# Chunk-band attention regrouped from head pairs over 64-query chunks to single heads over 128-query blocks: bias table, scores, softmax and value product

A Trainium2 kernel in Tile, reviewed for correctness before it was run.

## The reference

~~~python
import jax, jax.numpy as jnp
from jax import lax
import numpy as np
import jax
import jax.numpy as jnp
D_MODEL = 1024
BATCH = 1
SEQ = 512
DEPTH = 2
CHUNK = 64
MEM_LEN = 256
SGU_BLOCK = 128
A_GROUPS = 4
A_WIDTH = D_MODEL // 2
A_GROUP_DIM = A_WIDTH // A_GROUPS
POOL_WINDOWS = (2, 4, 8, 16)
B_WIDTH = D_MODEL // 2
B_GROUP_DIM = B_WIDTH // len(POOL_WINDOWS)
C_WIDTH = D_MODEL
CONV_K = 3
XATTN_HEADS = 4
XATTN_HEAD_DIM = D_MODEL // XATTN_HEADS
D_FF = ((8 * D_MODEL // 3 + 127) // 128) * 128
FFN_CONV_K = 3
LN_EPS = 1e-5
DEEPNORM_ALPHA = (2 * DEPTH) ** 0.25
DEEPNORM_BETA = (8 * DEPTH) ** -0.25
N_EVEN = (DEPTH + 1) // 2
N_ODD = DEPTH // 2
def layer_norm(x, g, b):
    xf = x.astype(jnp.float32)
    mu = jnp.mean(xf, axis=-1, keepdims=True)
    var = jnp.mean(jnp.square(xf - mu), axis=-1, keepdims=True)
    y = (xf - mu) * lax.rsqrt(var + LN_EPS)
    return (y * g.astype(jnp.float32) + b.astype(jnp.float32)).astype(x.dtype)
def causal_dwconv(x, w):
    k, c = w.shape
    return lax.conv_general_dilated(
        x, w[:, None, :].astype(x.dtype), window_strides=(1,), padding=[(k - 1, 0)],
        dimension_numbers=('NWC', 'WIO', 'NWC'), feature_group_count=c)
def trailing_mean_minus_self(v, window):
    seq = v.shape[1]
    vf = v.astype(jnp.float32)
    cs = jnp.cumsum(vf, axis=1)
    lagged = jnp.pad(cs, ((0, 0), (window, 0), (0, 0)))[:, :seq]
    count = jnp.minimum(jnp.arange(1, seq + 1), window).astype(jnp.float32)
    mean = (cs - lagged) / count[None, :, None]
    return (mean - vf).astype(v.dtype)
def mixer_ab(x, w_in, ln_g, ln_b, w_s, b_s, pool_w, pool_scale, w_out):
    bsz, seq, _ = x.shape
    proj = x @ w_in
    uv = jax.nn.gelu(proj[..., :2 * A_WIDTH])
    u, v = uv[..., :A_WIDTH], uv[..., A_WIDTH:]
    v = layer_norm(v, ln_g, ln_b)
    chunk_id = jnp.arange(SGU_BLOCK) // CHUNK
    mask = chunk_id[None, :] <= chunk_id[:, None]
    w_m = jnp.where(mask[None], w_s, 0.0).astype(v.dtype)
    vb = v.reshape(bsz, seq // SGU_BLOCK, SGU_BLOCK, A_GROUPS, A_GROUP_DIM)
    sp = jnp.einsum('gij,bnjgc->bnigc', w_m, vb) + b_s.T[None, None, :, :, None]
    y_a = u * sp.reshape(bsz, seq, A_WIDTH)
    xb = proj[..., 2 * A_WIDTH:].reshape(bsz, seq, len(POOL_WINDOWS), B_GROUP_DIM)
    pooled = jnp.stack([trailing_mean_minus_self(xb[:, :, g], w)
                        for g, w in enumerate(POOL_WINDOWS)], axis=2)
    y_b = jnp.einsum('bsgc,gcd->bsgd', pooled, pool_w).reshape(bsz, seq, B_WIDTH) * pool_scale
    return jnp.concatenate([y_a, y_b], axis=-1) @ w_out
def mixer_c(x, w_in, conv_w, w_out):
    proj = x @ w_in
    gate_b, gate_c, h = jnp.split(proj, 3, axis=-1)
    y = gate_b * causal_dwconv(gate_c * h, conv_w)
    return y @ w_out
def cross_attend(x, mem, wq, wkv, wo):
    bsz, seq, d = x.shape
    q = (x @ wq).reshape(bsz, seq, XATTN_HEADS, XATTN_HEAD_DIM)
    kv = mem @ wkv
    k = kv[..., :d].reshape(bsz, -1, XATTN_HEADS, XATTN_HEAD_DIM)
    v = kv[..., d:].reshape(bsz, -1, XATTN_HEADS, XATTN_HEAD_DIM)
    scores = jnp.einsum('bshd,bmhd->bhsm', q.astype(jnp.float32), k.astype(jnp.float32))
    probs = jax.nn.softmax(scores * (XATTN_HEAD_DIM ** -0.5), axis=-1).astype(x.dtype)
    out = jnp.einsum('bhsm,bmhd->bshd', probs, v).reshape(bsz, seq, d)
    return out @ wo
def conv_ffn(x, w_up, conv_w, conv_b, w_down):
    up = x @ w_up
    a, g = up[..., :D_FF], up[..., D_FF:]
    g = causal_dwconv(g, conv_w) + conv_b
    return (jax.nn.gelu(g) * a) @ w_down
def _normal(k, shape, scale):
    return jax.random.normal(k, shape, jnp.float32) * scale
def first_inputs(seed: int = 0) -> dict:
    key = jax.random.key(seed)
    ks = iter(jax.random.split(key, 32))
    d = D_MODEL
    beta = DEEPNORM_BETA
    x = _normal(next(ks), (BATCH, SEQ, d), 1.0)
    mem = _normal(next(ks), (BATCH, MEM_LEN, d), 1.0)
    ab_w_in = _normal(next(ks), (N_EVEN, d, 2 * A_WIDTH + B_WIDTH), d ** -0.5)
    sgu_ln_g = 1.0 + _normal(next(ks), (N_EVEN, A_WIDTH), 0.05)
    sgu_ln_b = _normal(next(ks), (N_EVEN, A_WIDTH), 0.02)
    sgu_w = _normal(next(ks), (N_EVEN, A_GROUPS, SGU_BLOCK, SGU_BLOCK), SGU_BLOCK ** -0.5)
    sgu_b = 1.0 + _normal(next(ks), (N_EVEN, A_GROUPS, SGU_BLOCK), 0.1)
    pool_w = _normal(next(ks), (N_EVEN, len(POOL_WINDOWS), B_GROUP_DIM, B_GROUP_DIM), B_GROUP_DIM ** -0.5)
    pool_scale = 1.0 + _normal(next(ks), (N_EVEN, B_WIDTH), 0.1)
    ab_w_out = _normal(next(ks), (N_EVEN, A_WIDTH + B_WIDTH, d), (A_WIDTH + B_WIDTH) ** -0.5 * beta)
    c_w_in = _normal(next(ks), (N_ODD, d, 3 * C_WIDTH), d ** -0.5)
    c_conv_w = _normal(next(ks), (N_ODD, CONV_K, C_WIDTH), CONV_K ** -0.5)
    c_w_out = _normal(next(ks), (N_ODD, C_WIDTH, d), C_WIDTH ** -0.5 * beta)
    ln_mix_g = 1.0 + _normal(next(ks), (DEPTH, d), 0.05)
    ln_mix_b = _normal(next(ks), (DEPTH, d), 0.02)
    xa_wq = _normal(next(ks), (DEPTH, d, d), d ** -0.5)
    xa_wk = _normal(next(ks), (DEPTH, d, d), d ** -0.5)
    xa_wv = _normal(next(ks), (DEPTH, d, d), d ** -0.5 * beta)
    xa_wkv = jnp.concatenate([xa_wk, xa_wv], axis=-1)
    xa_wo = _normal(next(ks), (DEPTH, d, d), d ** -0.5 * beta)
    ln_xa_g = 1.0 + _normal(next(ks), (DEPTH, d), 0.05)
    ln_xa_b = _normal(next(ks), (DEPTH, d), 0.02)
    ffn_w_up = _normal(next(ks), (DEPTH, d, 2 * D_FF), d ** -0.5)
    ffn_conv_w = _normal(next(ks), (DEPTH, FFN_CONV_K, D_FF), FFN_CONV_K ** -0.5)
    ffn_conv_b = _normal(next(ks), (DEPTH, D_FF), 0.02)
    ffn_w_down = _normal(next(ks), (DEPTH, D_FF, d), D_FF ** -0.5 * beta)
    ln_ffn_g = 1.0 + _normal(next(ks), (DEPTH, d), 0.05)
    ln_ffn_b = _normal(next(ks), (DEPTH, d), 0.02)
    return {"x": x, "mem": mem, "ab_w_in": ab_w_in, "sgu_ln_g": sgu_ln_g, "sgu_ln_b": sgu_ln_b,
            "sgu_w": sgu_w, "sgu_b": sgu_b, "pool_w": pool_w, "pool_scale": pool_scale,
            "ab_w_out": ab_w_out, "c_w_in": c_w_in, "c_conv_w": c_conv_w, "c_w_out": c_w_out,
            "ln_mix_g": ln_mix_g, "ln_mix_b": ln_mix_b, "xa_wq": xa_wq, "xa_wkv": xa_wkv,
            "xa_wo": xa_wo, "ln_xa_g": ln_xa_g, "ln_xa_b": ln_xa_b, "ffn_w_up": ffn_w_up,
            "ffn_conv_w": ffn_conv_w, "ffn_conv_b": ffn_conv_b, "ffn_w_down": ffn_w_down,
            "ln_ffn_g": ln_ffn_g, "ln_ffn_b": ln_ffn_b}
def first_block(x, mem, ab_w_in, sgu_ln_g, sgu_ln_b, sgu_w, sgu_b, pool_w, pool_scale,
              ab_w_out, c_w_in, c_conv_w, c_w_out, ln_mix_g, ln_mix_b, xa_wq, xa_wkv,
              xa_wo, ln_xa_g, ln_xa_b, ffn_w_up, ffn_conv_w, ffn_conv_b, ffn_w_down,
              ln_ffn_g, ln_ffn_b):
    alpha = DEEPNORM_ALPHA
    for layer in range(DEPTH):
        j = layer // 2
        if layer % 2 == 0:
            mix = mixer_ab(x, ab_w_in[j], sgu_ln_g[j], sgu_ln_b[j], sgu_w[j], sgu_b[j],
                           pool_w[j], pool_scale[j], ab_w_out[j])
        else:
            mix = mixer_c(x, c_w_in[j], c_conv_w[j], c_w_out[j])
        x = layer_norm(alpha * x + mix, ln_mix_g[layer], ln_mix_b[layer])
        x = layer_norm(alpha * x + cross_attend(x, mem, xa_wq[layer], xa_wkv[layer], xa_wo[layer]),
                       ln_xa_g[layer], ln_xa_b[layer])
        x = layer_norm(alpha * x + conv_ffn(x, ffn_w_up[layer], ffn_conv_w[layer],
                                            ffn_conv_b[layer], ffn_w_down[layer]),
                       ln_ffn_g[layer], ln_ffn_b[layer])
    return x
DEPTH_2 = 1
HEAD_DIM = 64
D_RWKV = 512
D_ATT = 512
D_MIX = D_RWKV + D_ATT
N_RWKV_HEADS = D_RWKV // HEAD_DIM
N_ATT_HEADS = D_ATT // HEAD_DIM
LORA_W = 64
LORA_A = 64
N_LEFT_CHUNKS = 8
BAND = (N_LEFT_CHUNKS + 1) * CHUNK
REL_CLIP = 128
N_REL = CHUNK + REL_CLIP
RMS_EPS = 1e-6
GN_EPS = 64e-5
D_SHIFT = 4 * D_RWKV + LORA_W + LORA_A
D_IN = D_SHIFT + 4 * D_ATT
def rms_norm(x, g):
    x32 = x.astype(jnp.float32)
    y = x32 * lax.rsqrt(jnp.mean(x32 * x32, axis=-1, keepdims=True) + RMS_EPS)
    return y.astype(x.dtype) * g
def token_shift(p, mu):
    prev = jnp.pad(p, ((0, 0), (1, 0), (0, 0)))[:, :-1]
    return p + mu * (prev - p)
def rwkv7_step(state, inp):
    r_t, w_t, k_t, v_t, a_t, b_t = inp
    sa = jnp.einsum('bhij,bhj->bhi', state, a_t)
    state = state * w_t[:, :, None, :] + sa[..., None] * b_t[:, :, None, :] + v_t[..., None] * k_t[:, :, None, :]
    y = jnp.einsum('bhij,bhj->bhi', state, r_t)
    return state, y
def rwkv7_mix(ps, w0, w2, a0, a2, k_k, k_a, r_k, lnx_g, lnx_b):
    b_, s_, _ = ps.shape
    f32 = jnp.float32
    r, k, v, g, wd, ad = jnp.split(ps, [D_RWKV, 2 * D_RWKV, 3 * D_RWKV, 4 * D_RWKV, 4 * D_RWKV + LORA_W], axis=-1)
    w_log = -jax.nn.softplus(-(w0 + jnp.tanh(wd) @ w2).astype(f32)) - 0.5
    decay = jnp.exp(-jnp.exp(w_log))
    a = jax.nn.sigmoid((a0 + ad @ a2).astype(f32))
    heads = lambda t: t.astype(f32).reshape(b_, s_, N_RWKV_HEADS, HEAD_DIM)
    r, k, v, decay, a = heads(r), heads(k), heads(v), heads(decay), heads(a)
    kk = k * k_k.astype(f32).reshape(N_RWKV_HEADS, HEAD_DIM)
    kk = kk / jnp.maximum(jnp.sqrt(jnp.sum(kk * kk, axis=-1, keepdims=True)), 1e-12)
    k = k * (1.0 + (a - 1.0) * k_a.astype(f32).reshape(N_RWKV_HEADS, HEAD_DIM))
    seq_first = lambda t: jnp.moveaxis(t, 1, 0)
    state0 = jnp.zeros((b_, N_RWKV_HEADS, HEAD_DIM, HEAD_DIM), f32)
    _, y = lax.scan(rwkv7_step, state0, (seq_first(r), seq_first(decay), seq_first(k), seq_first(v), seq_first(-kk), seq_first(kk * a)))
    y = jnp.moveaxis(y, 0, 1)
    mean = jnp.mean(y, axis=-1, keepdims=True)
    yc = y - mean
    y = yc * lax.rsqrt(jnp.mean(yc * yc, axis=-1, keepdims=True) + GN_EPS)
    y = y.reshape(b_, s_, D_RWKV) * lnx_g.astype(f32) + lnx_b.astype(f32)
    bonus = jnp.sum(r * k * r_k.astype(f32), axis=-1, keepdims=True) * v
    y = y + bonus.reshape(b_, s_, D_RWKV)
    return y.astype(ps.dtype), g
def chunk_band_attention(q, k, v, q_g, k_g, rel_bias):
    b_, s_, _ = q.shape
    nc = s_ // CHUNK
    pad = N_LEFT_CHUNKS * CHUNK
    def heads(t):
        return t.reshape(b_, s_, N_ATT_HEADS, HEAD_DIM).transpose(0, 2, 1, 3)
    q = heads(rms_norm(q.reshape(b_, s_, N_ATT_HEADS, HEAD_DIM), q_g).reshape(b_, s_, D_ATT))
    k = heads(rms_norm(k.reshape(b_, s_, N_ATT_HEADS, HEAD_DIM), k_g).reshape(b_, s_, D_ATT))
    v = heads(v)
    qc = q.reshape(b_, N_ATT_HEADS, nc, CHUNK, HEAD_DIM)
    def band(t):
        tp = jnp.pad(t, ((0, 0), (0, 0), (pad, 0), (0, 0))).reshape(b_, N_ATT_HEADS, nc + N_LEFT_CHUNKS, CHUNK, HEAD_DIM)
        return jnp.concatenate([tp[:, :, i:i + nc] for i in range(N_LEFT_CHUNKS + 1)], axis=3)
    kb, vb = band(k), band(v)
    s = jnp.einsum('bhnqd,bhnkd->bhnqk', qc, kb).astype(jnp.float32) * (HEAD_DIM ** -0.5)
    dist = jnp.arange(CHUNK)[:, None] + pad - jnp.arange(BAND)[None, :]
    rel_idx = jnp.clip(dist, -(CHUNK - 1), REL_CLIP) + (CHUNK - 1)
    bias = rel_bias[:, rel_idx].astype(jnp.float32)
    valid = (jnp.arange(nc)[:, None] * CHUNK + jnp.arange(BAND)[None, :] - pad) >= 0
    s = s + bias[None, :, None]
    s = jnp.where(valid[None, None, :, None, :], s, -1e30)
    p = jax.nn.softmax(s, axis=-1).astype(v.dtype)
    o = jnp.einsum('bhnqk,bhnkd->bhnqd', p, vb)
    return o.reshape(b_, N_ATT_HEADS, s_, HEAD_DIM).transpose(0, 2, 1, 3).reshape(b_, s_, D_ATT)
def second_inputs(seed: int = 0) -> dict:
    key = jax.random.key(seed)
    ks = jax.random.split(key, 22)
    n = lambda i, shape: jax.random.normal(ks[i], shape, jnp.float32)
    L = DEPTH_2
    return {
        'x': n(0, (BATCH, SEQ, D_MODEL)),
        'c': n(1, (BATCH, D_MODEL)),
        'norm_g': 1.0 + 0.1 * n(2, (L, D_MODEL)),
        'w_ada': n(3, (L, D_MODEL, 3 * D_MODEL)) * (0.5 * D_MODEL ** -0.5),
        'b_ada': 0.02 * n(4, (L, 3 * D_MODEL)),
        'w_in': n(5, (L, D_MODEL, D_IN)) * (D_MODEL ** -0.5),
        'mu_shift': jax.random.uniform(ks[6], (L, D_SHIFT), jnp.float32),
        'w0': -1.0 + 0.5 * n(7, (L, D_RWKV)),
        'w2': n(8, (L, LORA_W, D_RWKV)) * (0.5 * LORA_W ** -0.5),
        'a0': 0.5 * n(9, (L, D_RWKV)),
        'a2': n(10, (L, LORA_A, D_RWKV)) * (0.5 * LORA_A ** -0.5),
        'k_k': 0.85 + 0.05 * n(11, (L, D_RWKV)),
        'k_a': 1.0 + 0.05 * n(12, (L, D_RWKV)),
        'r_k': 0.1 * n(13, (L, N_RWKV_HEADS, HEAD_DIM)),
        'lnx_g': 1.0 + 0.1 * n(14, (L, D_RWKV)),
        'lnx_b': 0.02 * n(15, (L, D_RWKV)),
        'q_norm_g': 1.0 + 0.1 * n(16, (L, HEAD_DIM)),
        'k_norm_g': 1.0 + 0.1 * n(17, (L, HEAD_DIM)),
        'rel_bias': 0.5 * n(18, (L, N_ATT_HEADS, N_REL)),
        'w_out': n(19, (L, D_MIX, D_MODEL)) * (D_MIX ** -0.5),
    }
def second_block(x, c, norm_g, w_ada, b_ada, w_in, mu_shift, w0, w2, a0, a2, k_k, k_a, r_k, lnx_g, lnx_b, q_norm_g, k_norm_g, rel_bias, w_out):
    c_act = jax.nn.silu(c)
    for l in range(DEPTH_2):
        mod = c_act @ w_ada[l] + b_ada[l]
        shift, scale, gate = jnp.split(mod, 3, axis=-1)
        h = rms_norm(x, norm_g[l]) * (1.0 + scale[:, None, :]) + shift[:, None, :]
        proj = h @ w_in[l]
        ps = token_shift(proj[..., :D_SHIFT], mu_shift[l])
        pa = proj[..., D_SHIFT:]
        y_r, g_r = rwkv7_mix(ps, w0[l], w2[l], a0[l], a2[l], k_k[l], k_a[l], r_k[l], lnx_g[l], lnx_b[l])
        q, ka, va, g_a = jnp.split(pa, 4, axis=-1)
        y_a = chunk_band_attention(q, ka, va, q_norm_g[l], k_norm_g[l], rel_bias[l])
        y = jnp.concatenate([y_r * jax.nn.silu(g_r), y_a * jax.nn.silu(g_a)], axis=-1)
        x = x + gate[:, None, :] * (y @ w_out[l])
    return x
def setup_inputs(seed=0):
    out = dict(first_inputs(seed))
    for name, value in second_inputs(seed + 1).items():
        if name != "x":
            out[name + "_2"] = value
    return out
def reference(
    x, mem, ab_w_in, sgu_ln_g, sgu_ln_b, sgu_w, sgu_b, pool_w, pool_scale, ab_w_out, c_w_in,
    c_conv_w, c_w_out, ln_mix_g, ln_mix_b, xa_wq, xa_wkv, xa_wo, ln_xa_g, ln_xa_b, ffn_w_up,
    ffn_conv_w, ffn_conv_b, ffn_w_down, ln_ffn_g, ln_ffn_b, c_2, norm_g_2, w_ada_2, b_ada_2,
    w_in_2, mu_shift_2, w0_2, w2_2, a0_2, a2_2, k_k_2, k_a_2, r_k_2, lnx_g_2, lnx_b_2,
    q_norm_g_2, k_norm_g_2, rel_bias_2, w_out_2,
):
    x = first_block(
        x, mem, ab_w_in, sgu_ln_g, sgu_ln_b, sgu_w, sgu_b, pool_w, pool_scale, ab_w_out, c_w_in,
        c_conv_w, c_w_out, ln_mix_g, ln_mix_b, xa_wq, xa_wkv, xa_wo, ln_xa_g, ln_xa_b, ffn_w_up,
        ffn_conv_w, ffn_conv_b, ffn_w_down, ln_ffn_g, ln_ffn_b,
    )
    return second_block(
        x, c_2, norm_g_2, w_ada_2, b_ada_2, w_in_2, mu_shift_2, w0_2, w2_2, a0_2, a2_2, k_k_2,
        k_a_2, r_k_2, lnx_g_2, lnx_b_2, q_norm_g_2, k_norm_g_2, rel_bias_2, w_out_2,
    )
_drawn_inputs = setup_inputs
def setup_inputs(seed=0):
    import zlib
    import numpy as np
    out = dict(_drawn_inputs(seed))
    spreads = {}
    factors = {'sgu_ln_g': 7.416,
     'sgu_ln_b': 8.0,
     'sgu_b': 2.964,
     'ffn_conv_b': 8.0,
     'b_ada_2': 4.616,
     'w2_2': 5.457,
     'k_k_2': 39.01,
     'k_a_2': 6.187,
     'lnx_g_2': 4.535,
     'lnx_b_2': 26.996,
     'q_norm_g_2': 8.0,
     'k_norm_g_2': 8.0,
     'rel_bias_2': 6.832}
    for name, (base, spread) in spreads.items():
        noise = np.random.default_rng([zlib.crc32(name.encode()), seed]).standard_normal(out[name].shape)
        drawn = base * np.exp(spread * noise) if base else spread * noise
        out[name] = jnp.asarray(drawn.astype(out[name].dtype))
    for name, factor in factors.items():
        out[name] = (out[name] * factor).astype(out[name].dtype)
    return out
~~~

## The kernel before

This version passed the check below.

Parts that the change does not touch are left out, as marked.

~~~python
from contextlib import ExitStack
import numpy as np
import concourse.bass as bass
import concourse.tile as tile
from concourse import mybir
F32 = mybir.dt.float32
F32R = mybir.dt.float32r
BF16 = mybir.dt.bfloat16
AF = mybir.ActivationFunctionType
ALU = mybir.AluOpType
AX = mybir.AxisListType
P = 128
S = 512
D = 1024
KT = D // P
MEM = 256
DFF = 2816
NF = DFF // P
CHUNKS = ((0, 8), (8, 16), (16, 22))
ALPHA = 4.0 ** 0.25
LN_EPS = 1e-5
RMS_EPS = 1e-6
GN_EPS = 64e-5
EPS = (LN_EPS, RMS_EPS, GN_EPS, 0.0)
ALL = slice(0, S)
HALVES = (slice(0, 256), slice(256, 512))
FIRST, LAST = 6, 6
DIRECT = (1, 1)
DEFER = 1
QAT = 4
LAG = 1
DVE_ADD = ()
RK = 6
RING = ("mm", "mm", "pv", "ch", "ch", "ch")
HP = 300
FILL = (1.12, 3, 1.5, 4, 2.08, 4.16, 23.8, 9, 4.2, 0.4, 4)
DVE_SUB = (0, 2, 5)
OPEN = (16, 0, 4, 8, 1)
STAG = 0
LASTD = 6
KS = (0, 1, 2, 3, 4, 5)
NPART = 4
NORM = "aaaavvvv"
ORDER = (
    (0, "r5"), (0, "r9"),
    (1, "r2"), (1, "r10"), (1, "v0"), (1, "r6"),
    (2, "r7"), (2, "r3"), (2, "r11"),
    (3, "q17"), (3, "q21"),
    (4, "v1"), (4, "q18"), (4, "q22"), (4, "q19"), (4, "q23"), (4, "g0"), (4, "g1"), (4, "g2"),
    (5, "p0"), (5, "q20+a0"), (5, "p1"), (5, "q24+a1+p2"), (5, "g3"),
    (6, "a2+p3"), (6, "g4"), (6, "g5"), (6, "g6"), (6, "g7"), (6, "y4"), (6, "a3"),
    (7, "y5"), (7, "o0"), (7, "y6"), (7, "y7"),
)
def f32(ap):
    return ap.bitcast(F32)
def fm(v):
    return np.asarray(v).reshape(-1, P).T
VECS = {}
VEC_COLS = 0
CST = {}
CST_COLS = 0
def _reg(table, start, items):
    for name, n in items:
        table[name] = (start, n)
        start += n
    return start
VEC_COLS = _reg(VECS, 0, [
    ("ln_mix_g", 16), ("ln_mix_b", 16), ("ln_xa_g", 16), ("ln_xa_b", 16), ("ln_ffn_g", 16), ("ln_ffn_b", 16),
    ("pool_scale", 4), ("c_conv_w", 24), ("ffn_conv_w", 132), ("ffn_conv_b", 44),
    ("c_2", 8), ("norm_g_2", 8), ("b_ada_2", 24), ("mu_shift_2", 17), ("w0_2", 4), ("a0_2", 4), ("k_k_2", 4),
    ("k_a_2", 4), ("r_k_2", 4), ("lnx_g_2", 4), ("lnx_b_2", 4), ("q_norm_g_2", 1), ("k_norm_g_2", 1),
])
CST_COLS = _reg(CST, 0, [("ident", 128), ("ones_d", 128), ("ones_h", 128), ("mask1", 128), ("invc", 16), ("eyes", 32)])
def pack_vecs(i):
    cols = []
    for name, n in VECS_SRC:
        v = i[name]
        if name in ("q_norm_g_2", "k_norm_g_2"):
            v = np.concatenate([v, v])
        cols.append(fm(v))
    return np.concatenate(cols, axis=1)
VECS_SRC = [(n, c) for n, (s, c) in VECS.items()]
def constants():
    c = np.zeros((P, CST_COLS), np.float32)
    def put(name, v):
        s, n = CST[name]
        c[:, s : s + n] = v
    put("ident", np.eye(P))
    put("ones_d", np.full((P, P), 1.0 / D))
    h = np.arange(P) // 64
    put("ones_h", (h[:, None] == h[None]) / 64.0)
    r = np.arange(64)
    put("mask1", np.tile(np.concatenate([r[:, None] < r, r[:, None] <= r], axis=1), (2, 1)))
    put("eyes", np.tile(np.eye(32), (4, 1)))
    put("invc", np.broadcast_to(1.0 / np.arange(1, 17), (P, 16)))
    return c
def stationary(w, k0=0, k1=None):
    w = np.asarray(w)[k0:k1]
    k, m = w.shape
    return np.ascontiguousarray(
        w.reshape(k // P, P, m // P, P).transpose(2, 1, 0, 3).reshape(m // P, P, k // P * P))
def moving(w):
    w = np.asarray(w)
    k, n = w.shape
    return np.ascontiguousarray(
        w.reshape(k // 256, 2, P, n // 512, 512).transpose(3, 0, 2, 1, 4).reshape(n // 512 * (k // 256), P, 1024))
def layout(i):
    i = {k: np.asarray(v) for k, v in i.items()}
    a = {}
    a["cst"] = constants()
    a["vec"] = pack_vecs(i)
    a["xT"] = np.ascontiguousarray(i["x"][0].T).reshape(KT, P, S)
    a["memT"] = np.ascontiguousarray(i["mem"][0].T.reshape(4, 2, P, MEM).transpose(0, 2, 1, 3))
    w = i["ab_w_in"][0]
    a["ab_u"] = stationary(w[:, :512])
    a["ab_v"] = moving(w[:, 512:1024])
    a["ab_x"] = stationary(w[:, 1024:])
    a["ab_o"] = stationary(i["ab_w_out"][0])
    a["sgu_row"] = np.ascontiguousarray(
        np.concatenate([i["sgu_ln_g"][0], i["sgu_ln_b"][0], i["sgu_b"][0].reshape(-1)])[None])
    a["sgu_wT"] = np.ascontiguousarray(i["sgu_w"][0].transpose(2, 0, 1))
    a["pool_w"] = np.ascontiguousarray(i["pool_w"][0].transpose(1, 0, 2).reshape(P, 512))
    a["c_in"] = stationary(i["c_w_in"][0])
    a["c_o"] = stationary(i["c_w_out"][0])
    for l in range(2):
        a[f"xq{l}"] = stationary(i["xa_wq"][l])
        a[f"xk{l}"] = stationary(i["xa_wkv"][l][:, :D])
        a[f"xv{l}"] = moving(i["xa_wkv"][l][:, D:])
        a[f"xo{l}"] = stationary(i["xa_wo"][l])
        a[f"up{l}"] = stationary(i["ffn_w_up"][l])
        for c, (f0, f1) in enumerate(CHUNKS):
            a[f"dn{l}{c}"] = stationary(i["ffn_w_down"][l], f0 * P, f1 * P)
    a["ada"] = np.ascontiguousarray(i["w_ada_2"][0].reshape(KT, P, 3, D).transpose(0, 2, 1, 3))
    w = i["w_in_2"][0]
    a["in_r"] = stationary(w[:, :2688 + 512])
    a["in_va"] = moving(w[:, 3200:3712])
    a["in_ga"] = stationary(w[:, 3712:])
    a["lora"] = np.ascontiguousarray(np.concatenate([i["w2_2"][0], i["a2_2"][0]]))
    idx = np.clip(np.arange(64)[:, None] - np.arange(S)[None] + 448, -63, 128) + 63
    a["rb"] = np.ascontiguousarray(i["rel_bias_2"][0][:, idx]).reshape(4, P, S)
    a["out"] = stationary(i["w_out_2"][0])
    return a
class Prog:
    def __init__(self, ctx, tc, a):
        self.tc, self.nc, self.a = tc, tc.nc, a
        e = ctx.enter_context
        self.const = e(tc.tile_pool(name="const", bufs=1))
        self.dram = e(tc.tile_pool(name="dram", bufs=1, space=bass.MemoryType.DRAM))
        self.keep = e(tc.tile_pool(name="keep", bufs=1))
        self.n = self.n0 = self.nw = self.nb = 0
        self.first_block, self.ahead, self.pending = True, [], []
        nc = self.nc
        self.cst = self.const.tile([P, CST_COLS], F32, tag="cst", name="cst")
        self.vec = self.const.tile([P, VEC_COLS], F32, tag="vec", name="vec")
        self.eps = self.const.tile([P, 4], F32, tag="eps", name="eps")
        for n, e in enumerate(EPS):
            nc.vector.memset(self.eps[:, n : n + 1], e)
        self.one = self.const.tile([P, 1], F32, tag="one", name="one")
        nc.vector.memset(self.one, 1.0)
        self.warm = self.const.tile([P, 1], F32, tag="warm", name="warm")
        nc.scalar.copy(self.warm, self.one)
        self.ident = self.c("ident")
    def c(self, name):
        s, n = CST[name]
        return self.cst[:, s : s + n]
    def v(self, name, col):
        s, n = VECS[name]
        return self.vec[:, s + col : s + col + 1]
    def t(self, tag, shape, dt, bufs):
        self.n += 1
        return self.pool.tile(shape, dt, tag=tag, name=f"{tag}_{self.n}", bufs=bufs)
    def tmp(self):
        return self.t("t2", [P, S], F32, self.bufs["t2"])
    def xh(self):
        self.n += 1
        return self.keep.tile([P, 2, S], F32R, tag="xh", name=f"xh_{self.n}", bufs=8)
    def hd(self):
        return self.t("hd", [P, 2, S], F32R, self.bufs["hd"])
    def bank(self, tag="mm"):
        self.n += 1
        if self.first_block:
            if tag == "mm":
                tag = RING[self.nb % 6]
                self.nb += 1
            else:
                tag = "at"
        return self.psum.tile([P, 512], F32, tag=tag, name=f"{tag}_{self.n}", bufs=self.banks[tag])
    def split(self, t, src, n=None, eng=None):
# ... lines 189 to 192 left out
        return t
    def split_scaled(self, t, src, scale):
        self.nc.scalar.activation(t[:, 0, :], src, AF.Copy, scale=scale)
        self.nc.vector.scalar_tensor_tensor(out=t[:, 1, :], in0=src, scalar=scale, in1=f32(t[:, 0, :]),
                                            op0=ALU.mult, op1=ALU.subtract)
        return t
# ... lines 199 to 214 left out
    def pre_step(self, at):
        nc = self.nc
        if self.todo:
            key = self.todo.pop(0)
            t = self.t("vt", [P, 2, D], F32, 2)
            nc.gpsimd.tensor_copy(t[:, 1, 0:1], at[:, 0:1])
            nc.gpsimd.dma_start(out=t[:, 1, :], in_=self.a[key[0]][key[1]])
            self.due2.append((key, t))
        if len(self.due2) > 1 or not self.todo:
            for key, t in self.due2[:1]:
# ... lines 225 to 229 left out
                d = self.prep[key] = self.dram.tile([P, 2, D], F32, tag=name, name=name)
# ... lines 231 to 237 left out
    def raw(self):
# ... lines 239 to 243 left out
        return self.keep.tile([P, 1024], F32, tag="raw", name=f"raw_{self.n}", bufs=2)
    def wtile(self):
# ... lines 246 to 249 left out
        return self.keep.tile([P, 2, 1024], F32R, tag="w", name=f"w_{self.n}", bufs=4)
    def mm3(self, out, a, b, start, stop):
        (ah, al), (bh, bl) = a, b
        mm = self.nc.tensor.matmul
        mm(out, lhsT=ah, rhs=bh, start=start, stop=False)
        mm(out, lhsT=ah, rhs=bl, start=False, stop=False)
        mm(out, lhsT=al, rhs=bh, start=False, stop=stop)
    def lin(self, src, ms, xs, epi, n=S, first=0, last=0):
# ... lines 258 to 270 left out
        for m, w, ps in zip(ms, ws, banks):
            block(m, w, ps[:, HALVES[1]], HALVES[1])
        due = list(zip(ms, banks))
        for m in ms[first : len(ms) - last]:
            w = self.ahead.pop(0) if self.ahead else self.piece(self.a[src][m], nk * P)
            ps = self.bank()
            block(m, w, ps[:, :n], slice(0, n))
            if m >= 1:
                self.some()
            due.append((m, ps))
            while len(due) > LAG:
                epi(*due.pop(0), ALL)
        for d in due:
            epi(*d, ALL)
        ms = ms[len(ms) - last :]
# ... lines 286 to 323 left out
    def rsqrt(self, y, t, v, eps):
        nc = self.nc
        nc.scalar.activation(y, v, AF.Abs_reciprocal_sqrt, bias=self.eps[:, eps : eps + 1])
        nc.scalar.activation(t, y, AF.Square)
        nc.vector.scalar_tensor_tensor(out=t, in0=v, scalar=EPS[eps], in1=t, op0=ALU.add, op1=ALU.mult)
        nc.vector.tensor_scalar(out=t, in0=t, scalar1=-0.5, scalar2=1.5, op0=ALU.mult, op1=ALU.add)
        nc.vector.tensor_tensor(out=y, in0=y, in1=t, op=ALU.mult)
    def res_begin(self, g, b, layer, split=True):
        self.sz, self.sq = self.tmp(), self.tmp()
        self.norm = (g, b, layer, split)
        self.xs = [self.xh() for _ in range(KT)]
    def res_stat(self, m, ts):
# ... lines 336 to 344 left out
        if m < KT - direct:
            eng = nc.vector if ts.start and m in DVE_ADD else nc.gpsimd
            eng.tensor_tensor(out=sz, in0=self.x[0][:, ts] if m == 1 else sz, in1=z, op=ALU.add)
            eng.tensor_tensor(out=sq, in0=sq, in1=q, op=ALU.add)
        if m == KT - max(direct, 1):
            self.direct = [(sz, sq)]
        if m >= KT - direct:
            self.direct.append((z, q))
    def res_epi(self, m, ps, ts):
        x = self.x[m][:, ts]
        self.nc.vector.scalar_tensor_tensor(out=x, in0=x, scalar=ALPHA, in1=ps, op0=ALU.mult, op1=ALU.add)
        self.res_stat(m, ts)
    def ln_half(self, ts, stats):
# ... lines 358 to 360 left out
        for j in range(2):
            for i, s in enumerate(stats):
                nc.tensor.matmul(ps[:, 256 * j : 256 * j + 256], lhsT=self.c("ones_d"), rhs=s[j],
                                 start=i == 0, stop=i == len(stats) - 1)
        self.sqs = []
# ... lines 366 to 370 left out
        self.rsqrt(rs, t, vr, 0)
        yield True
        for k in range(KT):
            x = self.x[k][:, ts]
# ... lines 375 to 377 left out
            if split:
                hi, lo = self.xs[k][:, 0, ts], self.xs[k][:, 1, ts]
                nc.scalar.activation(hi, x, AF.Identity, bias=bk)
                nc.vector.scalar_tensor_tensor(out=lo, in0=x, scalar=bk, in1=f32(hi), op0=ALU.add, op1=ALU.subtract)
            else:
                if k % 2 == 0:
                    two = self.t("kt", [P, D], F32, 4)
                    self.sqs += [two[:, :S], two[:, S:]]
                nc.scalar.activation(self.sqs[k][:, :256], x, AF.Square, bias=bk)
            if k % 2:
                yield True
        if split:
            for k in range(KT):
# ... lines 391 to 395 left out
    def mixer_ab(self, xs):
# ... lines 397 to 461 left out
        self.lin("ab_o", range(8), ya + yb, self.res_epi, last=LAST)
    def conv3(self, dst, src, taps, bias=None):
        nc = self.nc
        if bias is None:
# ... lines 466 to 621 left out
    def ada_begin(self):
        nc = self.nc
        self.xd = self.dram.tile([KT, P, S], F32, tag="xd", name="xd")
        self.acc = [self.t("vt", [P, 2 * D], F32, 2) for _ in range(2)]
        self.cact = self.const.tile([P, KT], F32, tag="cact", name="cact")
        s, n = VECS["c_2"]
        nc.scalar.activation(self.cact, self.vec[:, s : s + n], AF.Silu)
        self.ada_at, self.ada_due = 0, []
    def ada_step(self, f, at):
        nc = self.nc
        if self.ada_due:
# ... lines 633 to 649 left out
    def ada_end(self):
        nc = self.nc
        part = self.const.tile([P, 96], F32, tag="part", name="part")
# ... lines 653 to 662 left out
        self.mod = self.const.tile([P, 24], F32, tag="mod", name="mod")
        nc.vector.tensor_tensor(out=self.mod, in0=ps[:, :24], in1=self.vec[:, s : s + n], op=ALU.add)
        s, n = VECS["norm_g_2"]
        self.hg = self.const.tile([P, KT], F32, tag="hg", name="hg")
# ... lines 667 to 699 left out
    def begin2(self):
        nc = self.nc
        self.mu1 = self.const.tile([P, 17], F32, tag="mu1", name="mu1")
# ... lines 703 to 705 left out
        self.ka1 = self.const.tile([P, 4], F32, tag="ka1", name="ka1")
# ... lines 707 to 709 left out
        self.hw0, self.ha0 = (self.const.tile([P, 4], F32, tag=n, name=n) for n in ("hw0", "ha0"))
# ... lines 711 to 713 left out
        self.qg = self.const.tile([P, 1], F32, tag="qg", name="qg")
        nc.vector.tensor_scalar(out=self.qg, in0=self.v("q_norm_g_2", 0), scalar1=0.125, scalar2=None, op0=ALU.mult)
        self.reset = self.pool.tile([P, S], BF16, tag="reset", name="reset")
# ... lines 717 to 783 left out
    def lin_g(self, src, m, xs, epi, ks=range(KT)):
# ... lines 785 to 792 left out
        yield 0.65
    def rt(self):
        return self.t("rt", [P, S], F32, 6)
    def c5(self):
        return self.t("c5", [P, 1280], F32, 2)
    def ysplit(self, tag):
# ... lines 799 to 804 left out
    def rwkv_pair(self, j):
# ... lines 806 to 844 left out
        ar = self.big("ar").rearrange("p (c b t) -> p c b t", c=8, b=2)
        bk = self.c5()[:, :1024].rearrange("p (c b t) -> p c b t", c=8, b=2)
        nc.vector.scalar_tensor_tensor(out=ar[:, :, 0, :], in0=ch(kk), scalar=-1.0, in1=ch(sg), op0=ALU.mult, op1=ALU.mult)
        nc.gpsimd.tensor_tensor(out=ar[:, :, 1, :], in0=ch(r), in1=ch(pt), op=ALU.mult)
        nc.gpsimd.tensor_tensor(out=kk, in0=kk, in1=av, op=ALU.mult)
        for hh in range(2):
            hs = slice(64 * hh, 64 * hh + 64)
            nc.vector.tensor_tensor(out=bk[hs, :, hh, :], in0=ch(kk)[hs], in1=ch(c)[hs], op=ALU.mult)
            nc.gpsimd.tensor_tensor(out=bk[hs, :, 1 - hh, :], in0=ch(k)[hs], in1=ch(c)[hs], op=ALU.mult)
        pc = self.pc4[:, 8 * j : 8 * j + 8]
        nc.vector.tensor_copy(pc, ch(pt)[:, :, 63])
        sav = self.sav4[:, 1024 * j : 1024 * j + 1024].rearrange("p (c t) -> p c t", c=8)
        for c4 in range(2):
            self.fill(FILL[2])
            pv = self.bank("ch")
            for c1 in range(4):
                cc = c4 * 4 + c1
                o = slice(c1 * P, c1 * P + P)
                if cc:
                    self.tr(pv[:, o], v[:, cc * 64 - 64 : cc * 64 + 64])
                else:
                    self.tr(pv[0:64, o], v[:, 448:512])
                    self.mm(pv[64:128, 0:64], lhsT=v[:, 0:64], rhs=self.ident[:, 0:64], start=True, stop=True)
            s4 = slice(c4 * 4, c4 * 4 + 4)
            pv = pv.rearrange("p (c t) -> p c t", c=4)
            nc.vector.tensor_copy(sav[64:128, s4, 0:64], pv[64:128, :, 0:64])
            if c4 == 0:
                nc.vector.tensor_copy(sav[0:64, 0:3, 64:128], pv[0:64, 1:4, 64:128])
                nc.vector.tensor_copy(sav[0:64, 7, 64:128], pv[0:64, 0, 64:128])
            else:
                nc.vector.tensor_copy(sav[0:64, 3:7, 64:128], pv[0:64, :, 64:128])
        m1 = self.mk1[:, j % 2]
        m2 = self.big("mk").rearrange("p (h c t) -> p h c t", h=2, c=8)
        masks = [self.c("mask1")[:, o : o + 64].unsqueeze(1).to_broadcast([P, 4, 64]) for o in (0, 64)]
        self.fill(FILL[3])
        for c4 in range(2):
            s4 = slice(c4 * 4, c4 * 4 + 4)
            pss = [self.bank(t) for t in ("ch", "at")]
            for c1 in range(4):
                cc = c4 * 4 + c1
                for hh in (1, 0):
                    hs = slice(64 * hh, 64 * hh + 64)
                    self.mm(pss[hh][:, c1 * P : c1 * P + P], lhsT=bk[hs, cc].rearrange("p b t -> p (b t)"),
                            rhs=ar[hs, cc].rearrange("p b t -> p (b t)"), start=True, stop=True)
            for hh in range(2):
                ps = pss[hh].rearrange("p (c t) -> p c t", c=4)
                for t, mask, o in ((m1, masks[0], 0), (m2, masks[1], 64)):
                    nc.vector.tensor_tensor(out=t[:, hh, s4, :], in0=ps[:, :, o : o + 64], in1=mask, op=ALU.mult)
# ... lines 893 to 913 left out
        for cc in range(8):
            for hh in range(2):
                o, v = slice(64 * hh, 64 * hh + 64), slice(64 - 64 * hh, 128 - 64 * hh)
                self.mm(ps[o, cc * 64 : cc * 64 + 64], lhsT=m1[v, hh, cc, :], rhs=sav[v, cc, o], start=True, stop=True)
        nc.scalar.copy(y, ps)
        return dict(j=j, ar=ar, mk=m2, bh=bh, sav=sav, pc=pc, y=y)
    def rwkv_invert(self, prs):
        nc = self.nc
        nb, tb, tm = self.c5()[:, :1024], self.c5()[:, :1024], self.rt()
        nc.gpsimd.dma_start(out=nb, in_=self.dn.rearrange("b n s t -> (b n) (s t)"))
        nb = nb.rearrange("p (s t) -> p s t", s=32)
# ... lines 925 to 927 left out
        for s in range(31, 0, -1):
            w = 32 - s
            o = tm[:, : s * w].rearrange("p (s t) -> p s t", s=s)
            nc.vector.tensor_tensor(out=o, in0=nb[:, 0:s, s : s + 1].to_broadcast([P, s, w]),
                                    in1=tbv[:, s : s + 1, s:].to_broadcast([P, s, w]), op=ALU.mult)
            nc.vector.tensor_tensor(out=tbv[:, 0:s, s:], in0=tbv[:, 0:s, s:], in1=o, op=ALU.add)
            self.fill(FILL[6] / 31)
        nc.gpsimd.dma_start(out=self.dt.rearrange("b n s t -> (b n) (s t)"), in_=tb)
        tt = self.mk1.rearrange("p a h c t -> p (a h c) t")
        td = self.c5()[:, :1024]
        tq = [self.rt() for _ in range(2)]
        nc.vector.memset(tt[32:64, :, 0:32], 0.0)
        nc.vector.memset(tt[96:128, :, 0:32], 0.0)
# ... lines 941 to 951 left out
        for v in range(2):
# ... lines 953 to 955 left out
            for g in range(16):
                c = slice(32 * g, 32 * g + 32)
                for o, q, hh in heads:
                    self.mm(ps[q, c], lhsT=prs[2 * v + g // 8]["sav"][o, g % 8, 64 * hh : 64 * hh + 32], rhs=tq[v][o, c],
                            start=True, stop=True)
            for o, q, hh in heads:
                nc.scalar.copy(tq[v][q, :], ps[q, :])
            self.fill(FILL[8])
        for v in range(2):
            ps = self.bank("ch")
            for g in range(16):
                c = slice(32 * g, 32 * g + 32)
                for o, q, hh in heads:
                    self.mm(ps[o, c], lhsT=tq[v][q, c], rhs=tt[q, 16 * v + g, 32:64], start=True, stop=True)
            for o, q, hh in heads:
                nc.scalar.copy(tt[o, 16 * v : 16 * v + 16, 32:64], ps[o, :].rearrange("p (n t) -> p n t", t=32))
            self.fill(FILL[8])
        return tt
    def t2dram(self, shape):
        self.n += 1
        return self.dram.tile(shape, F32, tag=f"d{self.n}", name=f"d{self.n}")
    def rwkv_chain(self, prs, tt):
# ... lines 978 to 983 left out
        def steps():
            st = None
            for cc in range(8):
# ... lines 987 to 989 left out
                if cc:
                    for i, pr in enumerate(prs):
                        for o in heads:
                            self.mm(ab[o, col(i)], lhsT=pr["ar"][o, cc, 0, :], rhs=st[o, i, :], start=True, stop=True)
                    nc.vector.tensor_tensor(out=rs, in0=rs, in1=four(ab[:, :256]), op=ALU.add)
                    for i, pr in enumerate(prs):
                        for o in heads:
                            self.mm(ps[o, col(i)], lhsT=st[o, i, :], rhs=pr["ar"][o, cc, 1, :], start=i == 0, stop=False)
                    if cc < 7:
                        nc.vector.tensor_tensor(out=st, in0=st, in1=pc4[:, :, cc : cc + 1].to_broadcast([P, 4, 64]),
                                                op=ALU.mult)
                    yield
                for i in range(4):
                    for o in heads:
                        self.mm(ab[o, col(i, 1)], lhsT=tt[o, 8 * i + cc, :], rhs=y4[o, i, cc, :], start=True, stop=True)
                nc.scalar.copy(sav4[0:64, :, cc, 0:64], four(ab[0:64, 256:]))
                nc.vector.tensor_copy(sav4[64:128, :, cc, 64:128], four(ab[64:128, 256:]))
                yield
                if cc < 7:
                    for i, pr in enumerate(prs):
                        for o in heads:
                            self.mm(ps[o, col(i, 1)], lhsT=pr["bh"][:, cc, o], rhs=sav4[:, i, cc, o], start=i + cc == 0, stop=False)
                for i, pr in enumerate(prs):
                    for hh, o in enumerate(heads):
                        self.mm(ps[o, col(i)], lhsT=sav4[:, i, cc, o], rhs=pr["mk"][:, hh, cc, :], start=False, stop=i == 3)
                if cc < 7:
                    sn = self.t("st", [P, 256], F32, 2).rearrange("p (i t) -> p i t", i=4)
                    if cc == 0:
                        nc.vector.tensor_copy(sn, four(ps[:, 256:]))
                    else:
                        nc.vector.tensor_tensor(out=sn, in0=st, in1=four(ps[:, 256:]), op=ALU.add)
                    st = sn
                nc.scalar.copy(rs, four(ps[:, :256]))
                yield
        def line(i, pr):
            y, j = pr["y"], pr["j"]
            self.mile = 6
            self.need(self.gs, (j,))
# ... lines 1028 to 1031 left out
            ps = self.bank("ch")
            self.mm(ps, lhsT=self.c("ones_h"), rhs=y, start=True, stop=True)
            nc.vector.tensor_tensor(out=y, in0=y, in1=ps, op=ALU.subtract)
            nc.scalar.activation(q, y, AF.Square)
            yield FILL[10]
            ps = self.bank("ch")
            self.mm(ps, lhsT=self.c("ones_h"), rhs=q, start=True, stop=True)
            self.rsqrt(q, t, ps, 2)
            nc.vector.scalar_tensor_tensor(out=y, in0=y, scalar=self.v("lnx_g_2", j), in1=q, op0=ALU.mult, op1=ALU.mult)
            nc.vector.tensor_tensor(out=y, in0=y, in1=bg[:, :S], op=ALU.add)
            nc.vector.scalar_tensor_tensor(out=y, in0=y, scalar=0.5, in1=bg[:, S:], op0=ALU.mult, op1=ALU.mult)
            self.ys[j] = self.split(ys, y)
            yield FILL[10]
        for _ in steps():
            self.fill(4 * FILL[9])
        lines = [line(i, pr) for i, pr in enumerate(prs)]
        n = 0
        while any(lines):
            for i, g in enumerate(lines):
                if g and n >= i * STAG:
                    us = next(g, None)
                    if us is None:
                        lines[i] = None
                    else:
                        self.fill(us)
            n += 1
    def att_v(self, half, xs):
        self.va += [self.t("va", [P, S], F32, 4) for _ in range(2)]
        banks = [self.bank() for _ in range(2)]
        for jj in range(4):
            w = self.ready("in_va", jj)
            for kk in range(2):
                k = 2 * jj + kk
                cs = slice(kk * 512, kk * 512 + 512)
                for s in range(2):
                    ss = slice((half * 2 + s) * P, (half * 2 + s) * P + P)
                    self.mm3(banks[s], (xs[k][:, 0, ss], xs[k][:, 1, ss]), (w[:, 0, cs], w[:, 1, cs]), k == 0, k == 7)
                    if k < 7:
                        yield 0.65
        for s in range(2):
            self.nc.scalar.copy(self.va[half * 2 + s], banks[s])
        yield 1.3
    def att_epi(self, m, ps):
        nc = self.nc
        t = self.qk[m] = self.t("rk", [P, S], F32, RK)
        q, u = self.tmp(), self.tmp()
        nc.scalar.copy(t, ps)
        nc.scalar.activation(u, ps, AF.Square)
        def norm():
            pn = self.bank("at")
            nc.tensor.matmul(pn, lhsT=self.c("ones_h"), rhs=u, start=True, stop=True)
            self.rsqrt(q, u, pn, 1)
            g = self.qg if m < 21 else self.v("k_norm_g_2", 0)
            nc.vector.scalar_tensor_tensor(out=t, in0=t, scalar=g, in1=q, op0=ALU.mult, op1=ALU.mult)
        self.after(2, norm)
    def att_probs(self, j):
        nc = self.nc
        q, k = self.qk[17 + j], self.qk[21 + j]
        while self.later:
            self.tick()
        if not self.probs:
            pb = [self.c5() for _ in range(2)]
            for i in range(4):
                nc.gpsimd.memset(pb[0][:, P * (i * (i + 1) // 2) + i * P + 64 :][:, :64], 0.0)
            self.probs = [t[:, P * (i * (i + 1) // 2) :][:, : i * P + P] for i in range(4) for t in pb]
        bias = self.rt()
        nc.gpsimd.dma_start(out=bias, in_=self.a["rb"][j])
        for c in range(8):
            w = (c + 1) * 64
            ps = self.bank("at")
            for hh in range(2):
                hs = slice(64 * hh, 64 * hh + 64)
                nc.tensor.matmul(ps[hs, :w], lhsT=q[hs, c * 64 : c * 64 + 64], rhs=k[hs, :w], start=True, stop=True)
            pr = self.probs[c][:, :w]
            sm = self.t("sm", [P, 4], F32, 4)
            nc.vector.tensor_tensor_reduce(out=pr, in0=ps[:, :w], in1=bias[:, S - w :], scale=1.0, scalar=-3e38,
                                           op0=ALU.add, op1=ALU.max, accum_out=sm[:, 3:4])
            nc.vector.tensor_scalar(out=sm[:, 0:1], in0=sm[:, 3:4], scalar1=-1.0, scalar2=None, op0=ALU.mult)
            nc.scalar.activation(pr, pr, AF.Exp, bias=sm[:, 0:1], accum_out=sm[:, 1:2])
            nc.vector.reciprocal(sm[:, 2:3], sm[:, 1:2])
            if NORM[c] == "a":
                nc.scalar.mul(pr, pr, sm[:, 2:3])
            else:
                (nc.vector if NORM[c] == "v" else nc.gpsimd).tensor_scalar(out=pr, in0=pr, scalar1=sm[:, 2:3], scalar2=None,
                                                                           op0=ALU.mult)
            yield 0.11 * (c + 1)
    def att_out(self, j):
        nc = self.nc
        pv = self.bank("pv")
        due = None
        def out(kt, c0, pt, n):
            pt = pt[:, : n * P].rearrange("p (c h t) -> p c h t", h=2, t=64)
            for hh in range(2):
                nc.tensor.matmul(pv[64 * hh : 64 * hh + 64, c0 * 64 : (c0 + n) * 64],
                                 lhsT=self.va[kt][:, j * P + 64 * hh : j * P + 64 * hh + 64], rhs=pt[:, :, hh, :],
                                 start=kt == 0, stop=(c0 + n, kt) in ((4, 1), (8, 3)))
        for kt, c0, n in ((0, 0, 4), (1, 2, 2), (0, 4, 4), (1, 4, 4), (2, 4, 4), (3, 6, 2)):
            tp = self.bank("at")
            for i in range(n):
                nc.tensor.transpose(tp[:, i * P : i * P + P], self.probs[c0 + i][:, kt * P : kt * P + P], self.ident)
            pt = self.rt()
            nc.vector.tensor_copy(pt[:, : n * P], tp[:, : n * P])
            if due:
                out(*due)
            due = kt, c0, pt, n
            yield 0.25 * n
        out(*due)
        self.ya = self.rt() if j < 3 else self.big("bh")[:, :S]
        nc.scalar.copy(self.ya, pv)
        if j < 3:
            nc.gpsimd.dma_start(out=self.yd[4 + j], in_=self.ya)
        yield 0.5
    def gate_epi(self, n):
        def epi(m, ps):
            t, u = self.tmp(), self.tmp()
            x = self.shift(m, ps, t) if n < 4 else ps
            self.nc.scalar.activation(u, x, AF.Tanh, scale=0.5)
            self.nc.vector.scalar_tensor_tensor(out=t, in0=u, scalar=1.0, in1=x, op0=ALU.add, op1=ALU.mult)
            self.nc.gpsimd.dma_start(out=self.gd[n], in_=t)
            self.gs[n] = True
        return epi
    def gated(self, n):
        nc = self.nc
        t = self.rt()
        nc.scalar.dma_start(out=t, in_=self.gd[n])
        if n < 7:
            y = self.rt()
            nc.scalar.dma_start(out=y, in_=self.yd[n])
        else:
            y = self.ya
        nc.vector.scalar_tensor_tensor(out=t, in0=t, scalar=0.5, in1=y, op0=ALU.mult, op1=ALU.mult)
        self.ys[n] = self.split(self.xh(), t)
        yield 0.1
    def out_begin(self):
        nc = self.nc
        self.res = [self.big("mk").rearrange("p (a t) -> p a t", a=2) for _ in range(4)]
        for i in range(4):
            nc.scalar.dma_start(out=self.res[i], in_=self.xd[2 * i : 2 * i + 2].rearrange("a p t -> p a t"))
        self.part = []
        for m in range(NPART):
            w, ps = self.ready("out", m), self.bank(("mm", "mm", "ch", "ch")[m])
            self.part.append((w, ps))
            for n, k in enumerate(KS):
                self.out_mm(ps, w, k, n == 0, False)
                yield 0.65
    def out_mm(self, ps, w, k, start, stop):
        cs = slice(k * P, (k + 1) * P)
        self.mm3(ps, (w[:, 0, cs], w[:, 1, cs]), (self.ys[k][:, 0, :], self.ys[k][:, 1, :]), start, stop)
    def out_end(self, out):
        nc = self.nc
        rest = [k for k in range(KT) if k not in KS]
        for m in range(8):
# ... lines 1184 to 1192 left out
            nc.vector.scalar_tensor_tensor(out=t, in0=ps, scalar=self.mod[:, 16 + m : 17 + m], in1=t,
                                           op0=ALU.mult, op1=ALU.add)
            (nc.sync if m % 2 else nc.scalar).dma_start(out=out[m], in_=t)
    def block2(self, xs, out):
        dr = lambda shape, name: self.dram.tile(shape, F32, tag=name, name=name)
        self.yd, self.gd = dr([8, P, S], "yd"), dr([8, P, S], "gd")
        self.dn, self.dt = dr([2, 64, 32, 32], "dn"), dr([2, 64, 32, 32], "dt")
        self.got, self.qk, self.probs, self.ys, self.gs, self.va = {}, {}, [], {}, {}, []
        self.later, self.mile = [], 0
        self.mk1 = self.t("mk1", [P, 2, 2, 8, 64], F32, 1)
# ... lines 1203 to 1205 left out
        sg = lambda n: self.lin_g(*(("in_r", 12 + n) if n < 4 else ("in_ga", n - 4)), xs, self.gate_epi(n))
        pr, at, mix = self.att_probs, self.att_out, self.mix
        make = {"r": rk, "q": qk, "g": sg, "p": pr, "a": at, "y": self.gated, "o": lambda n: self.out_begin(), "v": lambda h: self.att_v(h, xs)}
        self.bg = [(m, mix(*(make[w[0]](int(w[1:])) for w in ws.split("+")))) for m, ws in ORDER]
        for m, w, ps in self.due:
            self.rwkv_epi(m, ps)
        wad = self.got[16]
        self.nc.scalar.activation(wad[0:64, :], wad[0:64, :], AF.Tanh)
        self.urgent(True)
        pg = []
        for j in range(4):
# ... lines 1217 to 1227 left out
def program(tc, a, out, dbg=None):
    dbg = dbg or {}
    with ExitStack() as ctx:
        p = Prog(ctx, tc, a)
        nc = tc.nc
        def dump(name, ts):
            if name in dbg:
                for k, t in enumerate(ts):
                    nc.gpsimd.dma_start(out=dbg[name][k], in_=t)
        p.banks = {"mm": 2, "at": 2, "pv": 1, "ch": 3}
        p.psum = ctx.enter_context(tc.tile_pool(name="ps", bufs=1, space=bass.MemoryType.PSUM))
        with ExitStack() as c1:
            p.bufs, p.extra = {"t2": 8, "hd": 9}, 2
            p.pool = c1.enter_context(tc.tile_pool(name="p1", bufs=1))
            p.x = [p.pool.tile([P, S], F32, tag=f"x{k}", name=f"x{k}") for k in range(KT)]
# ... lines 1243 to 1257 left out
        with ExitStack() as c2:
            p.bufs, p.extra, p.first_block = {"t2": 3}, 0, False
            p.pool = c2.enter_context(tc.tile_pool(name="p2", bufs=1))
            p.begin2()
            p.block2(p.xs, out)
def kernel(**inputs):
# ... lines 1264 to 1267 left out
    a = {n: nc.dram_tensor(f"in_{n}", v.shape, mybir.dt.from_np(v.dtype), kind="ExternalInput").ap()
         for n, v in arrays.items()}
    out = nc.dram_tensor("out_y", (KT, P, S), F32, kind="ExternalOutput").ap()
# ... lines 1271 to 1273 left out
    y = r.results[0]["out_y"]
    return np.ascontiguousarray(np.asarray(y).reshape(D, S).T)[None]
~~~

## The change

The attention of the second block handles one head and 128 queries per step, in place of two stacked heads and 64 queries. The score matmuls then fill all 128 output partitions. The bias table becomes one `[128, 512]` tile per head and carries the chunk mask as -1e30, so the memset of the masked corners goes away. The value product walks the key tiles per head and accumulates both heads in the same `pv` bank.

~~~diff
--- before.py
+++ after.py
@@ -39,9 +39,8 @@
 STAG = 0
 LASTD = 6
 KS = (0, 1, 2, 3, 4, 5)
 NPART = 4
-NORM = "aaaavvvv"
 ORDER = (
     (0, "r5"), (0, "r9"),
     (1, "r2"), (1, "r10"), (1, "v0"), (1, "r6"),
     (2, "r7"), (2, "r3"), (2, "r11"),
@@ -135,10 +134,11 @@
     a["in_r"] = stationary(w[:, :2688 + 512])
     a["in_va"] = moving(w[:, 3200:3712])
     a["in_ga"] = stationary(w[:, 3712:])
     a["lora"] = np.ascontiguousarray(np.concatenate([i["w2_2"][0], i["a2_2"][0]]))
-    idx = np.clip(np.arange(64)[:, None] - np.arange(S)[None] + 448, -63, 128) + 63
-    a["rb"] = np.ascontiguousarray(i["rel_bias_2"][0][:, idx]).reshape(4, P, S)
+    q, k = np.arange(P)[:, None], np.arange(S)[None]
+    rb = i["rel_bias_2"][0][:, np.clip(q - k + 384, -63, 128) + 63]
+    a["rb"] = np.ascontiguousarray(np.where((q < 64) & (k >= 448), np.float32(-1e30), rb).reshape(8, P, S))
     a["out"] = stationary(i["w_out_2"][0])
     return a
 class Prog:
     def __init__(self, ctx, tc, a):
@@ -1089,53 +1089,55 @@
         q, k = self.qk[17 + j], self.qk[21 + j]
         while self.later:
             self.tick()
         if not self.probs:
-            pb = [self.c5() for _ in range(2)]
-            for i in range(4):
-                nc.gpsimd.memset(pb[0][:, P * (i * (i + 1) // 2) + i * P + 64 :][:, :64], 0.0)
-            self.probs = [t[:, P * (i * (i + 1) // 2) :][:, : i * P + P] for i in range(4) for t in pb]
-        bias = self.rt()
-        nc.gpsimd.dma_start(out=bias, in_=self.a["rb"][j])
-        for c in range(8):
-            w = (c + 1) * 64
-            ps = self.bank("at")
+            self.probs = [[t[:, P * (i * (i + 1) // 2) :][:, : i * P + P] for i in range(4)]
+                          for t in (self.c5(), self.c5())]
+        bias = [self.rt() for _ in range(2)]
+        for hh in range(2):
+            nc.gpsimd.dma_start(out=bias[hh], in_=self.a["rb"][2 * j + hh])
+        for i in range(4):
+            w = (i + 1) * P
+            pss = [self.bank("at") for _ in range(2)]
             for hh in range(2):
                 hs = slice(64 * hh, 64 * hh + 64)
-                nc.tensor.matmul(ps[hs, :w], lhsT=q[hs, c * 64 : c * 64 + 64], rhs=k[hs, :w], start=True, stop=True)
-            pr = self.probs[c][:, :w]
-            sm = self.t("sm", [P, 4], F32, 4)
-            nc.vector.tensor_tensor_reduce(out=pr, in0=ps[:, :w], in1=bias[:, S - w :], scale=1.0, scalar=-3e38,
-                                           op0=ALU.add, op1=ALU.max, accum_out=sm[:, 3:4])
-            nc.vector.tensor_scalar(out=sm[:, 0:1], in0=sm[:, 3:4], scalar1=-1.0, scalar2=None, op0=ALU.mult)
-            nc.scalar.activation(pr, pr, AF.Exp, bias=sm[:, 0:1], accum_out=sm[:, 1:2])
-            nc.vector.reciprocal(sm[:, 2:3], sm[:, 1:2])
-            if NORM[c] == "a":
-                nc.scalar.mul(pr, pr, sm[:, 2:3])
-            else:
-                (nc.vector if NORM[c] == "v" else nc.gpsimd).tensor_scalar(out=pr, in0=pr, scalar1=sm[:, 2:3], scalar2=None,
-                                                                           op0=ALU.mult)
-            yield 0.11 * (c + 1)
+                nc.tensor.matmul(pss[hh][:, :w], lhsT=q[hs, i * P : i * P + P], rhs=k[hs, :w], start=True, stop=True)
+            for hh in range(2):
+                pr = self.probs[hh][i]
+                sm = self.t("sm", [P, 4], F32, 4)
+                nc.vector.tensor_tensor_reduce(out=pr, in0=pss[hh][:, :w], in1=bias[hh][:, S - w :], scale=1.0,
+                                               scalar=-3e38, op0=ALU.add, op1=ALU.max, accum_out=sm[:, 3:4])
+                nc.vector.tensor_scalar(out=sm[:, 0:1], in0=sm[:, 3:4], scalar1=-1.0, scalar2=None, op0=ALU.mult)
+                nc.scalar.activation(pr, pr, AF.Exp, bias=sm[:, 0:1], accum_out=sm[:, 1:2])
+                nc.vector.reciprocal(sm[:, 2:3], sm[:, 1:2])
+                if i < 2:
+                    nc.scalar.mul(pr, pr, sm[:, 2:3])
+                else:
+                    nc.vector.tensor_scalar(out=pr, in0=pr, scalar1=sm[:, 2:3], scalar2=None, op0=ALU.mult)
+            yield 0.25 * (i + 1)
     def att_out(self, j):
         nc = self.nc
         pv = self.bank("pv")
         due = None
-        def out(kt, c0, pt, n):
-            pt = pt[:, : n * P].rearrange("p (c h t) -> p c h t", h=2, t=64)
+        def out(hh, blocks, pt):
+            o = slice(64 * hh, 64 * hh + 64)
+            for kt, at in blocks:
+                n = S - kt * P
+                nc.tensor.matmul(pv[o, kt * P :], lhsT=self.va[kt][:, j * P + 64 * hh : j * P + 64 * hh + 64],
+                                 rhs=pt[:, at : at + n], start=kt == 0, stop=kt == 3)
+        for blocks in (((0, 0),), ((1, 0),), ((2, 0), (3, 256))):
             for hh in range(2):
-                nc.tensor.matmul(pv[64 * hh : 64 * hh + 64, c0 * 64 : (c0 + n) * 64],
-                                 lhsT=self.va[kt][:, j * P + 64 * hh : j * P + 64 * hh + 64], rhs=pt[:, :, hh, :],
-                                 start=kt == 0, stop=(c0 + n, kt) in ((4, 1), (8, 3)))
-        for kt, c0, n in ((0, 0, 4), (1, 2, 2), (0, 4, 4), (1, 4, 4), (2, 4, 4), (3, 6, 2)):
-            tp = self.bank("at")
-            for i in range(n):
-                nc.tensor.transpose(tp[:, i * P : i * P + P], self.probs[c0 + i][:, kt * P : kt * P + P], self.ident)
-            pt = self.rt()
-            nc.vector.tensor_copy(pt[:, : n * P], tp[:, : n * P])
-            if due:
-                out(*due)
-            due = kt, c0, pt, n
-            yield 0.25 * n
+                tp, n = self.bank("at"), 0
+                for kt, _ in blocks:
+                    for i in range(kt, 4):
+                        nc.tensor.transpose(tp[:, n : n + P], self.probs[hh][i][:, kt * P : kt * P + P], self.ident)
+                        n += P
+                pt = self.rt()
+                nc.vector.tensor_copy(pt[:, :n], tp[:, :n])
+                if due:
+                    out(*due)
+                due = hh, blocks, pt
+                yield 0.25 * n / P
         out(*due)
         self.ya = self.rt() if j < 3 else self.big("bh")[:, :S]
         nc.scalar.copy(self.ya, pv)
         if j < 3:
~~~

## The check

The check is the build for the chip, then a run in the instruction-level simulator with its race detector on. The run must end, and the outputs must be finite and agree with the reference within bounds. The ways it can end:

A. it passes
B. a data race: two accesses to the same memory (SBUF, PSUM or DRAM) that nothing orders, a PSUM bank conflict among them
C. a semaphore race: a wait that different increments can meet, or an increment or clear that is not ordered with a wait and can change what the wait sees
D. deadlock or hang: instructions wait on each other for ever, whether the build finds the cycle, the simulator stops, or the run times out
E. NaN or inf turns up in an output or on the way
F. wrong values: finite, but they differ from the reference by more than the check allows
G. a read of memory that was never written or still holds another tile's data, or an access out of bounds
H. the build refuses the kernel: no space, an operand or instruction that the hardware rules do not allow, or a check of the builder such as low-precision accumulation
I. the chip stops the program with an error

## The review, before the run

**Bias and mask.** Block `i` reads `bias[hh][:, S - w :]` with `w = 128(i+1)`. Column `key` is therefore table column `384 - 128i + key`, and `q - k + 384` gives `q + 128i - key`, the true distance. The masked cells, `q < 64` and `k >= 448`, are the second chunk of the block seen from the first. With 8 chunks and 8 left chunks, no other key is out of band. The shape `(8, P, S)` matches `self.a["rb"][2 * j + hh]`, and float32 is kept. Safe.

**Softmax.** Every row has a live key, so the max is finite. A masked score becomes Exp of about -1e30, which is 0, so it adds nothing to the sum and writes the zeros that the memset used to supply. Safe.

**Probability views.** Offsets 0, 128, 384, 768 with widths 128 to 512 end at 1280, the `c5` width. A transpose reads `kt <= i` only, so every byte it reads has been written. Safe.

**`pv` accumulation.** For each head, kt=0 starts over all 512 columns, then kt=1, 2, 3 add to columns 128, 256, 384 onward. The heads use partitions 0-63 and 64-127, which are different quadrants. The Trainium skill's PSUM page makes the zero region bank × quadrant, so one head's start leaves the other alone. The packing `((2, 0), (3, 256))` gives 256 + 128 columns and matches `rhs=pt[:, at : at + n]`. Safe.

**PSUM slots.** `pss` takes both "at" banks, but no yield falls between allocation and the last read. The reduction that frees the first bank does not wait for the second matmul. Safe.

**`rt` slots.** There are 6. `att_probs` now holds 2 bias tiles across its yields, where it held 1. `att_out` holds 2 `pt` tiles at its peak. Together that is 4, one more than before. What the foreground chain holds is partly in omitted lines, so a small deadlock risk stays.

**Reuse of `self.probs` between pairs.** This deserves the least trust. There is one set of probability tiles for all four pairs, and `ORDER` has `"q24+a1+p2"` and `"a2+p3"`. So `att_out(1)` and `att_probs(2)` are handed to `mix` together. Tile orders conflicting accesses by the order in which the code issues them. If p2's write is issued before a1's read, a1 legally reads pair 2's probabilities, with no race.

`mix` is not shown. Taking one step of each generator in turn is the natural reading, and the old order fits it exactly:
- a1 finished chunks 0-1 in step 1, chunks 2-3 in step 2, chunks 4-5 in step 5 and chunks 6-7 in step 6.
- p2's write of chunk `c` came after a1's step `c+1`, so chunk 4 was written just after step 5, its last read.

The new `att_out` steps are (kt0,h0), (kt0,h1), (kt1,h0), (kt1,h1), (kt2+3,h0), (kt2+3,h1). Each `att_probs` step overwrites block `i` of both heads:
- After a1 step 1, p2 with `i = 0` overwrites `probs[0][0]` and `probs[1][0]`. Step 2 still has to transpose `probs[1][0]` for pair 1.
- After step 2, p2 with `i = 1` overwrites both `probs[hh][1]`. Steps 3 and 4 still need their kt=1 columns.
- After step 3, p2 with `i = 2` overwrites both `probs[hh][2]`. Steps 4, 5 and 6 still need them.
- After step 4, p2 with `i = 3` overwrites both `probs[hh][3]`, before steps 5 and 6.

Advancing by accumulated time does not help: a1's first step costs 1.0 and p2's first only 0.25, so p2 still writes before a1's step 2. A `mix` that ran a1 to its end before p2 would be safe, but then the "+" between them would serve no purpose. Pairs 1 and 2 would get attention weights of the wrong pair, finite and of order one, which reach the output through `gated` and `out`.

Chances: A 0.16, B 0.02, C 0.01, D 0.06, E 0.01, F 0.70, G 0.02, H 0.02, I 0.00.

Forecast: F.

## The result

The version gave wrong values.

~~~text
output 0 (1, 512, 1024): relative error 8.939e-02 (under 2e-2 is asked for); farthest at (0, 321, 432): -1.5128679275512695 for 0.11882296204566956
~~~

## Why

**The fault.** One set of probability tiles serves all four head pairs. It is built once under `if not self.probs`, and `att_probs(j)` overwrites it for each pair. `ORDER`, which the change leaves alone, joins a reader and the next writer in `"q24+a1+p2"` and `"a2+p3"`, and hands both generators to `mix`.

Tile orders two conflicting accesses to one tile by the order in which the code issues them. If p2's write is issued before a1's read, a1 reads pair 2's weights in a properly ordered way. That gives no race, no unwritten read and no NaN, only finite wrong values.

The body of `mix` is left out. If it takes one step of each part in turn, the old code was safe. Old `att_out` read tiles c = 0-1 for the last time in its step 1, c = 2-3 in step 2, c = 4-5 in step 5 and c = 6-7 in step 6. Old `att_probs` wrote tile c after reader step c+1, so no write came before the last read.

The change alters both sides. The new reader loops over key tiles outermost and heads inside: `for blocks in (((0, 0),), ((1, 0),), ((2, 0), (3, 256))):`. The new writer fills block `i` of both heads before its yield. Taken in turn:

| Reader step | Transposes | Already overwritten by the next pair |
|---|---|---|
| 1 | head 0, kt 0, blocks 0-3 | nothing |
| 2 | head 1, kt 0, blocks 0-3 | block 0 |
| 3 | head 0, kt 1, blocks 1-3 | block 1 |
| 4 | head 1, kt 1, blocks 1-3 | blocks 1, 2 |
| 5 | head 0, kt 2 and 3 | blocks 2, 3 |
| 6 | head 1, kt 2 and 3 | blocks 2, 3 |

Pairs 1 and 2 then mix their own weights with those of the following pair. If the entries of `ORDER` run one after another, pair 0 is clear because `"p1"` comes after `"q20+a0"`, and pair 3 because nothing overwrites it. The wrong `self.ya` goes through `gated` and the final product, which spreads it over all output channels. The reported farthest point, token 321, lies in query block 2 (256-383), where the table has wrong weights for both heads. Every block has some, so this agrees with the account without proving it.

**Repair.** None is shown. A small one is in `ORDER` alone: replace `(5, "q24+a1+p2")` by `(5, "q24+a1"), (5, "p2")` and `(6, "a2+p3")` by `(6, "a2"), (6, "p3")`. Both forms already occur, as `"q20+a0"` and `"p1"`. Each reader should then finish before the next writer is issued, which removes the cause at the price of overlap. Not run.

To keep the overlap, `att_out` could go by query block, reading block `i` of both heads in full no later than step `i+1`. A second set of probability tiles is another way, if space allows. Neither was run.

The bias table with its -1e30 corner, the score matmuls, the softmax, the `pt` column offsets and the `pv` start flags check out by arithmetic and need no edit.

**Not settled.** The stepping rule of `mix` is inferred. No run isolates the attention output, and the figure 8.939e-02 was not derived.

## On a chip

Yes, on the explanation above the chip would give the same kind of wrong values without any error, because the misplaced write is issued before the read in program order and the generated synchronisation would enforce that order. This rests on the code; no chip run is shown.

## The review in hindsight

The forecast was right. The deciding step was to ask who next writes the probability tiles: "There is one set of probability tiles for all four pairs, and `ORDER` has `"q24+a1+p2"` and `"a2+p3"`." That led from the diff to an unchanged table that states which generators overlap.

The second useful step was to run the old code through the same guess about `mix`. Under that guess the old writer came after the old reader's last read of every chunk, with no step to spare for chunk 4, written just after step 5. This supported the guess and showed that the old loop order carried a condition which the new order breaks.

The review also saw why the fault would be finite and silent: conflicting accesses are ordered as issued, so a late read is legal. That made B and G unlikely for this fault.

The stepping of `mix` remained an inference, and the review said so. Of the places it closed as safe, the bias index, the mask, the column packing and the `pv` quadrants hold up when worked again.

## What to carry to other kernels

When the loop order of a generator changes, list the step of its last read of each shared tile and the step at which any interleaved generator next writes that tile. Look in unchanged scheduling tables for the pairs that overlap. Automatic dependency tracking keeps conflicting accesses to a tile in issue order, so a write issued too early need not show up as a race or an unwritten read and can appear as wrong values alone. An odd-looking order in the old code may be what kept the reuse safe.
